# A change to a kernel

A Trainium2 kernel in raw Bass. Each change is traced through the code before it is run; then its result is given, and at the end why.

## The inputs

From the reference program:

~~~python
D_MODEL = 1024
BATCH = 1
SEQ = 256
DEPTH = 2
HEAD_DIM = 64
SB_HEADS = 8
DIFF_HEADS = 4
SB_WIDTH = SB_HEADS * HEAD_DIM
DIFF_QK_WIDTH = DIFF_HEADS * 2 * HEAD_DIM
DIFF_VDIM = 2 * HEAD_DIM
DIFF_WIDTH = DIFF_HEADS * DIFF_VDIM
MIX_WIDTH = SB_WIDTH + DIFF_WIDTH
QKV_WIDTH = 3 * SB_WIDTH + 2 * DIFF_QK_WIDTH + DIFF_WIDTH
SPLITS = [SB_WIDTH, 2 * SB_WIDTH, 3 * SB_WIDTH,
          3 * SB_WIDTH + DIFF_QK_WIDTH, 3 * SB_WIDTH + 2 * DIFF_QK_WIDTH]
Q_BLOCK = 128
N_BUCKETS = 32
MAX_DISTANCE = 128
D_FF_DENSE = 2816
N_EXPERTS = 8
TOP_K = 2
D_FF_EXPERT = 3584
MOE_BLOCK = 128
N_DENSE = (DEPTH + 1) // 2
N_MOE = DEPTH // 2
NORM_EPS = 1e-6
kernel_name = "hybrid_stickbreak_diffattn_moe"
_drawn_inputs = setup_inputs
def setup_inputs(seed: int = 0) -> dict:
    key = jax.random.key(seed)
    ks = jax.random.split(key, 24)
    f32 = jnp.float32
    nrm = lambda k, shape, s: jax.random.normal(k, shape, f32) * s
    gain = lambda k, shape: 1.0 + 0.02 * jax.random.normal(k, shape, f32)
    return {
        "x": jax.random.normal(ks[0], (BATCH, SEQ, D_MODEL), f32),
        "w_in": nrm(ks[1], (DEPTH, D_MODEL, QKV_WIDTH), D_MODEL ** -0.5),
        "w_out": nrm(ks[2], (DEPTH, MIX_WIDTH, D_MODEL), MIX_WIDTH ** -0.5),
        "attn_norm": gain(ks[3], (DEPTH, D_MODEL)),
        "ffn_norm": gain(ks[4], (DEPTH, D_MODEL)),
        "sb_out_norm": gain(ks[5], (DEPTH, HEAD_DIM)),
        "diff_subln": gain(ks[6], (DEPTH, DIFF_VDIM)),
        "lambda_q1": nrm(ks[7], (DEPTH, HEAD_DIM), 0.1),
        "lambda_k1": nrm(ks[8], (DEPTH, HEAD_DIM), 0.1),
        "lambda_q2": nrm(ks[9], (DEPTH, HEAD_DIM), 0.1),
        "lambda_k2": nrm(ks[10], (DEPTH, HEAD_DIM), 0.1),
        "rel_bias": nrm(ks[11], (N_BUCKETS, DIFF_HEADS), 0.5),
        "dense_w_gate": nrm(ks[12], (N_DENSE, D_MODEL, D_FF_DENSE), D_MODEL ** -0.5),
        "dense_w_up": nrm(ks[13], (N_DENSE, D_MODEL, D_FF_DENSE), D_MODEL ** -0.5),
        "dense_w_down": nrm(ks[14], (N_DENSE, D_FF_DENSE, D_MODEL), D_FF_DENSE ** -0.5),
        "router_w": nrm(ks[15], (N_MOE, D_MODEL, N_EXPERTS), D_MODEL ** -0.5),
        "expert_w_gate": nrm(ks[16], (N_MOE, N_EXPERTS, D_MODEL, D_FF_EXPERT), D_MODEL ** -0.5),
        "expert_w_up": nrm(ks[17], (N_MOE, N_EXPERTS, D_MODEL, D_FF_EXPERT), D_MODEL ** -0.5),
        "expert_w_down": nrm(ks[18], (N_MOE, N_EXPERTS, D_FF_EXPERT, D_MODEL), D_FF_EXPERT ** -0.5),
        "final_norm": gain(ks[19], (D_MODEL,)),
    }
def setup_inputs(seed=0):
    import zlib
    import numpy as np
    out = dict(_drawn_inputs(seed))
    spreads = {}
    factors = {'lambda_q2': 3.016, 'final_norm': 2.843}
    for name, (base, spread) in spreads.items():
        noise = np.random.default_rng([zlib.crc32(name.encode()), seed]).standard_normal(out[name].shape)
        drawn = base * np.exp(spread * noise) if base else spread * noise
        out[name] = __import__('jax').numpy.asarray(drawn.astype(out[name].dtype))
    for name, factor in factors.items():
        out[name] = (out[name] * factor).astype(out[name].dtype)
    return out
~~~

## The kernel

This version passes the check below. Parts that the changes do not touch are left out, as marked.

~~~python
from contextlib import ExitStack
import math
import numpy as np
import concourse.bass as bass
from concourse import mybir
F32 = mybir.dt.float32
F32R = mybir.dt.float32r
BF16 = mybir.dt.bfloat16
I32 = mybir.dt.int32
ALU = mybir.AluOpType
ACT = mybir.ActivationFunctionType
AX = mybir.AxisListType
P = 128
D = 1024
S = 256
TT = S // P
KT = D // P
DEPTH = 2
SB_HEADS, DF_HEADS, HD = 8, 4, 64
# ... lines 20 to 22 left out
FE = 3584
NE = 8
EPS = 1e-6
CH = 512
# ... lines 27 to 34 left out
E_CH = FE // CH
PROJ = 12
WOUT = 4
DENSE_GU = 4 * D_FULL + 2
DENSE_DN = FD * D // (P * PIECE)
LAYER1 = PROJ + WOUT + DENSE_GU + DENSE_DN
MOE0 = LAYER1 + PROJ + WOUT
# ... lines 42 to 45 left out
TAB = MAX_BLOCKS + 1
# ... lines 47 to 90 left out
def build(nc, x, w_in, w_out, attn_norm, ffn_norm, sb_out_norm, diff_subln, lambda_q1, lambda_k1,
          lambda_q2, lambda_k2, rel_bias, dense_w_gate, dense_w_up, dense_w_down, router_w,
          expert_w_gate, expert_w_up, expert_w_down, final_norm, consts, out):
    with ExitStack() as ctx:
        def sb(name, shape, dt=F32, stack=ctx):
            return stack.enter_context(nc.sbuf_tensor(name, shape, dt))
        def sem(name):
            return ctx.enter_context(nc.semaphore(name))
# ... lines 99 to 101 left out
        xs = sb("xs", [P, TT, D])
        hn = sb("hn", [P, TT, D])
        gain = sb("gain", [P, D])
# ... lines 105 to 110 left out
        row_ss, row_ln, row_rstd, row_fine, row_var, row_tmp = (
            sb(n, [P, TT]) for n in ("row_ss", "row_ln", "row_rstd", "row_fine", "row_var", "row_tmp"))
        head_ss, head_ln, head_rstd, head_fine, head_var, head_tmp = (
            sb(n, [P, 16]) for n in ("head_ss", "head_ln", "head_rstd", "head_fine", "head_var", "head_tmp"))
        nlam = sb("nlam", [P, DEPTH])
        bias = sb("bias", [P, DF_HEADS, S])
        ps = ctx.enter_context(nc.psum_tensor("ps", [P, 8, 512], F32))
# ... lines 118 to 120 left out
        with ExitStack() as phase:
# ... lines 122 to 140 left out
            with ExitStack() as early:
# ... lines 142 to 147 left out
                vrow = sb("vrow", [DF_HEADS, 384], F32, early)
                flip = sb("flip", [P, P], F32, early)
                norm_rows = sb("norm_rows", [2 * DEPTH * KT, P], F32, early)
# ... lines 151 to 159 left out
        with ExitStack() as phase:
# ... lines 161 to 164 left out
            y_of = se("y_of", [P, 2, TT, D])
            ye_hi = se("ye_hi", [P, D], F32R)
# ... lines 167 to 171 left out
            onehotT = se("onehotT", [P, TT, P], F32R)
            he_hi = se("he_hi", [P, 2, 4, P], F32R)
            he_lo = se("he_lo", [P, 2, 4, P], F32R)
            ye_lo = se("ye_lo", [P, D], F32R)
# ... lines 176 to 203 left out
            gate = se("gate", [P, TT, TAB])
# ... lines 205 to 209 left out
            nbi = se("nbi", [P, 1], I32)
        x_rows = nc.dram_tensor("x_rows", (MAX_BLOCKS * P, D), F32, kind="Internal").ap()
# ... lines 212 to 217 stand in the diff
        neg_one = cst[:, C_NONE:C_NONE + P]
        ones = cst[:, C_ONE:C_ONE + P]
        iota = cst[:, C_IOTA:C_IOTA + P]
        raw_in = [sem(f"raw_in{i}") for i in range(RAW)]
        hi_ready, lo_ready, piece_used = sem("hi_ready"), sem("lo_ready"), sem("piece_used")
        x_in = [sem("x_in0"), sem("x_in1")]
# ... lines 224 to 230 stand in the diff
        xg_done, rows_scaled, rw_ready = sem("xg_done"), sem("rows_scaled"), sem("rw_ready")
        x_c0 = [sem("x_c0_0"), sem("x_c0_1")]
        x_done, tile0_done = [sem("x_done0"), sem("x_done1")], sem("tile0_done")
        c0_done = sem("c0_done")
        eps_done, row_rstd_done = sem("eps_done"), sem("row_rstd_done")
        row_ss_done = sem("row_ss_done")
        ss_done, head_sums, head_rstd_done, sb_rows = (sem(n) for n in ("ss_done", "head_sums", "head_rstd_done", "sb_rows"))
        rows_done = [sem("rows_done0"), sem("rows_done1")]
        t_done, t_hi, t_lo = sem("t_done"), sem("t_hi"), sem("t_lo")
        q_df_saved, k_df_saved, q_sb_saved, k_sb_saved, v_sb_saved = (
            sem(n) for n in ("q_df_saved", "k_df_saved", "q_sb_saved", "k_sb_saved", "v_sb_saved"))
        z_done, absz_done, ln_done, sp_done, spm_done, tri_done, a_done, am_done, pv_done = (
            sem(n) for n in ("z_done", "absz_done", "ln_done", "sp_done", "spm_done", "tri_done", "a_done", "am_done", "pv_done"))
        z0_done, zd0_done, v_df_saved = sem("z0_done"), sem("zd0_done"), sem("v_df_saved")
        sbo_saved = sem("sbo_saved")
        zd_done, mx_done, e_done, w_done, wt_done, wt_saved, pvd_done = (
            sem(n) for n in ("zd_done", "mx_done", "e_done", "w_done", "wt_done", "wt_saved", "pvd_done"))
        lam_sum, lam_exp = sem("lam_sum"), sem("lam_exp")
        vrow_mm, vrow_done, scratch_done, bias_in = sem("vrow_mm"), sem("vrow_done"), sem("scratch_done"), sem("bias_in")
        bias_mm, bias_done = sem("bias_mm"), sem("bias_done")
        silu_done, hid_done, hT_turned, hT_hi_done, hT_lo_done = (
            sem(n) for n in ("silu_done", "hid_done", "hT_turned", "hT_hi_done", "hT_lo_done"))
        rT_done, rT_last, lg_done, gap_done, ge_done, chosen_done, pos_done, tab_done = (
            sem(n) for n in ("rT_done", "rT_last", "lg_done", "gap_done", "ge_done", "chosen_done", "pos_done", "tab_done"))
# ... lines 255 to 261 stand in the diff
            sem(n) for n in ("zero_set", "zeroed", "dest_done", "x_sent", "xrow_in"))
        y_saved, y_sent, row_done, row_kept = (sem(n) for n in ("y_saved", "y_sent", "row_done", "row_kept"))
        y_got = [[sem(f"y_got{i}{t}") for t in range(TT)] for i in range(2)]
        out_rows, out_sent = sem("out_rows"), sem("out_sent")
        dve_chain, act_chain = sem("dve_chain"), sem("act_chain")
        win_v = [w_in[l].rearrange("(k p) n -> p k n", p=P) for l in range(DEPTH)]
# ... lines 268 to 296 left out
        ORDER = expert_pieces()
        assert len(ORDER) == PER_BLOCK and PER_BLOCK % RAW == 0 and PER_BLOCK % SPL == 0
        AT = {k: i for i, k in enumerate(ORDER)}
# ... lines 300 to 302 left out
        def nth(n, b=None):
            return n if b is None else b * PER_BLOCK + n
        def split_hi(act, n, b=None):
            act.wait_ge(raw_in[n % RAW], landed(n, b))
            if n >= SPL:
                act.wait_ge(piece_used, nth(n - SPL + 1, b))
            width = PIECE if b is not None or n > 0 else PIECE // 2
            nc.scalar.activation(w_hi[:, n % SPL, 0:width], raw[:, n % RAW, 0:width], ACT.Copy).then_inc(hi_ready, 1)
        def split_lo(dve, n, b=None):
            dve.wait_ge(hi_ready, nth(n + 1, b))
            nc.vector.tensor_tensor(w_lo[:, n % SPL, :], raw[:, n % RAW, :],
                                    w_hi[:, n % SPL, :].bitcast(F32), ALU.subtract).then_inc(lo_ready, 1)
# ... lines 315 to 318 left out
        def _(sp):
# ... lines 320 to 350 left out
            def load_block(b, e, first=False, last_block=False):
                before, after = (None, 1) if first else (b - 1, b + 1)
                for i, (kind, c, h) in enumerate(ORDER):
                    if i == Y_STORE and not first:
                        sp.wait_ge(y_saved, b)
                        sp.dma_start(y_blocks[bass.ds(before, 1)].rearrange("b p d -> (b p) d"), yrow[:]).then_inc(y_sent, 16)
                    if i == X_LOAD and not last_block:
                        if first:
                            sp.wait_ge(x_sent, 16 * 2 * TT)
                        else:
                            sp.wait_ge(y_sent, b * 16)
                        sp.wait_ge(ga_done, b * 2 + 2)
                        sp.dma_start(xrow[:], x_blocks[bass.ds(after, 1)].rearrange("b p d -> (b p) d")).then_inc(xrow_in, 16)
                    if kind == "down":
                        src = edown_v[e, :, 4 * c + 2 * h:4 * c + 2 * h + 2, :]
                    else:
                        src = (egate_v if kind == "gate" else eup_v)[e, :, 4 * h:4 * h + 4, c * CH:c * CH + CH]
                    load(MOE0 + i, src.rearrange("e p k n -> (e p) k n"), b)
            load_block(0, slice(0, 1), first=True)
            sp.wait_ge(tab_done, 1)
            final = sp.value_load(nbi[0:1, 0:1], min_val=3, max_val=MAX_BLOCKS - 1)
            with sp.Fori(1, final) as b:
# ... lines 373 to 389 stand in the diff
                    last = nc.gpsimd.affine_select(out=v, in_=v, compare_op=ALU.is_gt, fill=0.0, base=0,
                                                   pattern=[[0, 2], [1, P]], channel_multiplier=-1)
                return last
            for l in range(DEPTH):
# ... lines 394 to 407 left out
                if l == 0:
                    pool.wait_ge(x_done[1], 1)
# ... lines 410 to 432 left out
        def _(pe):
            def add(o, stationary, moving, start=False, stop=False):
                return pe.matmul(o, stationary, moving, start=start, stop=stop, skip_group_check=True)
            def keep_running(count, bank):
                for i in range(count):
                    pe.matmul(ps[:, bank, 0:P], ident, ident, start=True, stop=True, skip_group_check=True)
            def high(n, b=None):
                pe.wait_ge(hi_ready, nth(n + 1, b))
                return w_hi[:, n % SPL, :]
            def low(n, b=None):
                pe.wait_ge(lo_ready, nth(n + 1, b))
                return w_lo[:, n % SPL, :]
            def columns_out(n, bank, half, turn_others=None):
                def out_tile(ct):
                    return ps[:, bank + ct // 2, (ct % 2) * S:(ct % 2) * S + S]
                def part(w, k, ct):
                    return w[:, k * CH + ct * P:k * CH + ct * P + P]
                hi = high(n)
# ... lines 451 to 461 left out
                lo = low(n)
# ... lines 463 to 465 left out
                last.then_inc(piece_used, 1)
            def rows_out(n, bank, half, ends=False, opens=0, tiles=range(TT)):
                hi = high(n)
                for t in tiles:
# ... lines 470 to 474 left out
                    lo = low(n)
# ... lines 476 to 479 left out
                if t == TT - 1:
                    last.then_inc(piece_used, 1)
            def turn_rows(pairs):
                for t in range(TT):
                    for i, j in enumerate(pairs):
                        for q in range(2):
                            last = pe.transpose(ps[:, 6 + i, (2 * q + t) * P:(2 * q + t) * P + P],
# ... lines 487 to 494 stand in the diff
                        pe.wait_ge(x_c0[t], m)
                    else:
                        pe.wait_ge(x_done[t], m)
                    for i, j in enumerate(pairs):
                        for q in range(2):
                            last = pe.transpose(ps[:, bank + i, (2 * q + t) * P:(2 * q + t) * P + P],
                                                xs[:, t, (2 * j + q) * P:(2 * j + q) * P + P], ident)
# ... lines 502 to 512 stand in the diff
                    turn_x(2 * l, (2, 3))
                def columns(i, bank):
                    columns_out(n0 + i, bank, i % 2, turn_second if l > 0 and i == 0 else None)
                def rows_of(i, bank, tiles=range(TT)):
                    rows_out(n0 + i, bank, i % 2, tiles=tiles)
# ... lines 518 to 529 left out
                def add_stays(g):
                    pe.wait_ge(spm_done, PAIRS * l + g + 1)
                    for m in range(2):
                        bank = ps[:, (2, 4)[g % 2] + m, :]
                        pe.matmul(bank[:, 0:ZW], neg_tri, spl[:, g % 2, m, :], start=False, stop=False, skip_group_check=True)
                        last = pe.matmul(bank[:, P:S], neg_one, spl[:, g % 2, m, S:ZW], start=False, stop=True,
                                         skip_group_check=True)
# ... lines 537 to 546 left out
                def scores(h):
                    if h >= 1:
                        pe.wait_ge(mx_done, STEPS * l + 2 * h)
                    for t in range(TT):
                        for c in range(2):
                            q = qk_df[HD * c:HD * c + HD, h, t * P:t * P + P]
                            k = qk_df[HD * c:HD * c + HD, 4 + h, 0:P * (t + 1)]
                            last = pe.matmul(ps[:, 4 + c, S * t:S * t + P * (t + 1)], q, k, start=True, stop=True,
                                             skip_group_check=True)
# ... lines 556 to 586 left out
                pe.matmul(ps[:, 6, 0:S], ones, diag[:].rearrange("p t k -> p (t k)"), start=True, stop=True,
                          skip_group_check=True).then_inc(rB_spread, 1)
# ... lines 589 to 649 left out
                def w_out(i, tiles=range(TT), ends=False):
                    rows_out(n0 + PROJ + i, 2 + 2 * (i % 2), 1 - i // 2, ends, 1, tiles)
                pe.wait_ge(t_lo, 12 * l + 6)
                pe.wait_ge(a_done, PAIRS * l + 3)
# ... lines 654 to 662 stand in the diff
                turn_x(2 * l + 1, (0, 1))
                w_out(3, (1,))
                if l == 0:
                    def turn_dense(n):
                        pe.wait_ge(hid_done, n + 1)
                        width = CH if n < D_FULL else D_REST
# ... lines 669 to 673 left out
                    def rest_out(n, bank):
                        hi, lo = high(n), low(n)
# ... lines 676 to 682 left out
                        last.then_inc(piece_used, 1)
# ... lines 684 to 707 left out
                    def down_hi(i, c, t):
                        hi, at = high(PROJ + WOUT + DENSE_GU + i), slice(t * P, t * P + P)
# ... lines 710 to 713 left out
                    def down_lo(i, c, t):
                        lo, at = low(PROJ + WOUT + DENSE_GU + i), slice(t * P, t * P + P)
# ... lines 716 to 720 left out
                    for i in range(DENSE_DN - 2):
# ... lines 722 to 729 left out
                        last.then_inc(piece_used, 1)
                    pe.wait_ge(hT_lo_done, D_FULL + 1)
                    for c in range(2):
                        for t in range(TT):
# ... lines 734 to 737 left out
                            if (c, t) == (1, 1):
                                last.then_inc(piece_used, 1)
# ... lines 740 to 743 left out
                            elif c == 0:
                                last.then_inc(c0_done, 1)
                            else:
                                last.then_inc(piece_used, 1)
            def logits(k):
                for t in range(TT):
# ... lines 750 to 761 stand in the diff
            pe.wait_ge(rT_last, 1)
            logits(6)
            logits(7).then_inc(lg_done, 1)
            keep_running(6, 7)
            pe.wait_ge(chosen_done, 1)
            pe.matmul(ps[:, 6, 0:NE], counts[:, 0, :], chosen[:, 0, :], start=True, stop=True, skip_group_check=True)
# ... lines 768 to 770 left out
            pe.matmul(ps[:, 6, 2 * NE:3 * NE], counts[:, 1, :], chosen[:, 1, :], start=False, stop=True,
                      skip_group_check=True).then_inc(pos_done, 1)
# ... lines 773 to 779 left out
            def gather():
                keep_running(4, 7)
                pe.wait_ge(hot_ready, 1)
                for j in range(2):
                    for q in range(4):
                        k = 4 * j + q
                        for t in range(TT):
# ... lines 787 to 797 stand in the diff
                    n = MOE0 + AT[(kind, c, half)]
                    hi = high(n, b)
                    if kind == "gate" and c == 0:
                        pe.wait_ge(ga_lo, b * 2 + half + 1)
                    o = ps[:, (0 if kind == "gate" else 2) + c % 2, :]
# ... lines 803 to 806 left out
                    lo = low(n, b)
                    for k in range(4):
                        last = add(o, xe_hi[:, 4 * half + k, :], lo[:, k * CH:k * CH + CH], stop=(half == 1 and k == 3))
                    last.then_inc(piece_used, 1)
                def turn_hidden(c):
                    pe.wait_ge(ehid_done, b * E_CH + c + 1)
# ... lines 813 to 815 left out
                def expert_down(c, half):
                    n = MOE0 + AT[("down", c, half)]
                    hi = high(n, b)
                    if half == 0:
                        pe.wait_ge(eh_lo, b * E_CH + c + 1)
# ... lines 821 to 824 left out
                    for f in range(2):
                        for o in range(2):
                            add(ps[:, 4 + o, :], he_lo[:, c % 2, 2 * half + f, :], hi[:, f * D + o * CH:f * D + o * CH + CH])
                    lo = low(n, b)
                    for f in range(2):
                        for o in range(2):
# ... lines 831 to 836 stand in the diff
                        expert_in("gate", c, 1)
                    if 0 < c < E_CH:
                        turn_hidden(c - 1)
                    if c == 2 and last_block:
                        pe.wait_ge(last_hot, 1)
                        for t in range(TT):
                            last = pe.transpose(ps[:, 6, t * P:t * P + P], hot32[:, t, :], ident)
                        last.then_inc(hot_t, 1)
                    if c == E_CH - 1 and not last_block:
                        turn_gathered(b)
                    if c < E_CH:
                        expert_in("up", c, 0)
# ... lines 849 to 855 stand in the diff
                        expert_down(c - 1, 1)
            gather()
            expert_block(0, True)
            pe.wait_ge(tab_done, 1)
            final = pe.value_load(nbi[0:1, 0:1], min_val=3, max_val=MAX_BLOCKS - 1)
# ... lines 861 to 875 stand in the diff
                ins.then_inc(act_chain, 1)
                act.wait_ge(act_chain, steps[0])
            def copy(dst, src, scale=1.0):
                return nc.scalar.activation(dst, src, ACT.Copy, scale=scale)
            def both(banks):
                return banks.rearrange("p a s -> p (a s)")
            def inverse_root(dst, ln, sums, size):
                link(nc.scalar.activation(ln, sums, ACT.Ln, scale=1.0 / size, bias=eps[:, 0:1]))
                return nc.scalar.activation(dst, ln, ACT.Exp, scale=-0.5)
            def square_rows(m, t, junk):
                if m == 0:
                    act.wait_ge(x_in[t], 16)
                else:
                    act.wait_ge(x_done[t], m)
                nc.scalar.activation(junk, xs[:, t, :], ACT.Square, accum_out=row_ss[:, t:t + 1]).then_inc(row_ss_done, 1)
            def row_norms(m):
                for t in range(TT):
                    square_rows(m, t, hn[:, t, :])
                row_root(m)
            def row_root(m):
                act.wait_ge(row_ss_done, TT * (m + 1))
                inverse_root(row_rstd[:], row_ln[:], row_ss[:], D).then_inc(row_rstd_done, 1)
            def turned(r, pairs, scale, bank=6, place=0):
                for i, j in enumerate(pairs):
                    act.wait_ge(t_done, 4 * r + place + i + 1)
                    copy(both(aT_hi[:, 2 * j:2 * j + 2, :]), ps[:, bank + i, :], scale).then_inc(t_hi, 1)
# ... lines 902 to 909 left out
            def router_rows(pairs):
                for i, j in enumerate(pairs):
                    act.wait_ge(t_done, 4 * 5 + j + 1)
                    copy(both(rT[:, 2 * j:2 * j + 2, :]), ps[:, 6 + i, :]).then_inc(rT_done, 1)
            nc.scalar.preload_act_table_set("natural_log_exp_and_others")
            for l in range(DEPTH):
                n0 = LAYER1 * l
                if l == 0:
                    act.wait_ge(eps_done, 1)
                    act.wait_ge(gT_saved, 1)
                    turned_x(0, (0, 1), 4)
# ... lines 921 to 928 stand in the diff
                    row_norms(2)
                    turned_x(3, (2, 3))
                    split_hi(act, n0 + 2)
                def stay_logs(g):
# ... lines 933 to 935 left out
                    nc.scalar.activation(a, a, ACT.Ln, bias=1.0).then_inc(ln_done, 1)
                def weights(g):
                    act.wait_ge(tri_done, PAIRS * l + g + 1)
                    bank = (2, 4)[g % 2]
                    nc.scalar.activation(att[:, g], ps[:, bank:bank + 2, 0:ZW], ACT.Exp).then_inc(a_done, 1)
# ... lines 941 to 1010 left out
                if l == 0:
# ... lines 1012 to 1025 left out
                    def keep_hidden(n):
                        act.wait_ge(hT_turned, n + 1)
                        copy(both(hT_hi[:, 4 * n:4 * n + chunk(n) // S, :]),
                             both(ps[:, 4 * (n % 2):4 * (n % 2) + 2, :])[:, 0:chunk(n)]).then_inc(hT_hi_done, 1)
# ... lines 1030 to 1043 left out
                    split_hi(act, g + 5)
                    keep_hidden(D_FULL)
                    for i in range(g + 6, LAYER1 + 1):
                        split_hi(act, i)
                    nc.scalar.preload_act_table_set("natural_log_exp_and_others")
# ... lines 1049 to 1058 stand in the diff
            def scale_rows():
                act.wait_ge(ga_done, 2)
                act.wait_ge(r_done, 4)
                for t in range(TT):
                    copy(hn[:, t, :], hn[:, t, :], row_fine[:, t:t + 1]).then_inc(rows_scaled, 1)
            def gathered(count):
# ... lines 1065 to 1073 stand in the diff
            def expert_block(b, first, last_block=False):
                def hi_of(kind, c, half):
                    if not (first and AT[(kind, c, half)] < SPL):
                        split_hi(act, MOE0 + AT[(kind, c, half)], b)
                def silu(c):
                    act.wait_ge(piece_used, nth(MOE0 + AT[("up", c, 1)] + 1, b))
                    nc.scalar.activation(sil[:, c % 2, :], ps[:, c % 2, :], ACT.Silu).then_inc(esilu_done, 1)
                for c in range(E_CH + 1):
# ... lines 1082 to 1096 left out
                    if c > 0:
                        act.wait_ge(et_done, b * E_CH + c)
                        copy(both(he_hi[:, (c - 1) % 2]), ps[:, 7, :]).then_inc(eh_hi, 1)
# ... lines 1100 to 1109 left out
            final = act.value_load(nbi[0:1, 0:1], min_val=3, max_val=MAX_BLOCKS - 1)
            with act.Fori(1, final) as b:
                expert_block(b, False)
# ... lines 1113 to 1124 stand in the diff
            def link(ins):
                steps[0] += 1
                ins.then_inc(dve_chain, 1)
                dve.wait_ge(dve_chain, steps[0])
            V = nc.vector
            def both(banks):
                return banks.rearrange("p a s -> p (a s)")
            def mean_square(v, sums, size):
                return V.tensor_scalar(v, sums, 1.0 / size, EPS, ALU.mult, ALU.add)
            def refine(fine, y, v, tmp):
                link(V.scalar_tensor_tensor(out=tmp, in0=y, scalar=-0.5, in1=y, op0=ALU.mult, op1=ALU.mult))
                link(V.tensor_tensor(fine, tmp, v, ALU.mult))
                return V.scalar_tensor_tensor(out=fine, in0=fine, scalar=1.5, in1=y, op0=ALU.add, op1=ALU.mult)
            def root(m):
                dve.wait_ge(row_ss_done, TT * (m + 1))
                link(mean_square(row_var[:], row_ss[:], D))
# ... lines 1141 to 1156 stand in the diff
            def turned(r, pairs, gain_column, place=0):
                for i, j in enumerate(pairs):
                    dve.wait_ge(t_hi, 4 * r + place + i + 1)
                    low_part(both(aT_lo[:, 2 * j:2 * j + 2, :]), ps[:, 6 + i, :], gain_column,
                             both(aT_hi[:, 2 * j:2 * j + 2, :])).then_inc(t_lo, 1)
# ... lines 1162 to 1170 left out
            def add_half(m, c, t):
# ... lines 1172 to 1174 left out
                elif c == 1:
                    dve.wait_ge(piece_used, end)
                elif m == 2:
                    dve.wait_ge(c0_done, 1)
                else:
                    dve.wait_ge(piece_used, end - 1)
                xv = xs[:, t, c * CH:c * CH + CH]
                V.tensor_tensor(xv, xv, ps[:, (0 if m == 2 else 2) + 2 * c + t, :], ALU.add).then_inc((x_c0, x_done)[c][t], 1)
            V.memset(eps[:], EPS).then_inc(eps_done, 1)
            dve.wait_ge(gT_turned, 1)
            V.tensor_copy(gT[:].rearrange("p m k -> p (m k)"), ps[:, 3, 0:2 * DEPTH * KT]).then_inc(gT_saved, 1)
            dve.wait_ge(gT_saved, 1)
            for l in range(DEPTH):
                n0 = LAYER1 * l
                if l == 0:
                    turned_x(0, (0, 1), 4)
                    dve.wait_ge(raw_in[0], 16)
                    V.tensor_copy(w_hi[:, 0, PIECE // 2:PIECE], raw[:, 0, PIECE // 2:PIECE]).then_inc(second_half, 1)
                    dve.wait_ge(second_half, 1)
# ... lines 1194 to 1204 stand in the diff
                    bank = (2, 4)[g % 2]
                    V.tensor_scalar(ab[:, g % 2].bitcast(I32), ps[:, bank:bank + 2, 0:ZW].bitcast(I32), SIGN, None,
# ... lines 1207 to 1216 left out
                def scores(s):
# ... lines 1218 to 1220 left out
                    dve.wait_ge(zd_done, DF_HEADS * l + h + 1)
                    dve.wait_ge(zd0_done, DF_HEADS * l + h + 1)
# ... lines 1223 to 1236 left out
                def rows(c0, t, n_heads):
                    return hn[:, t, c0:c0 + HALF].rearrange("p (h d) -> p h d", h=n_heads)
# ... lines 1239 to 1247 stand in the diff
                r_columns = rB[:].unsqueeze(1).to_broadcast([P, 4, S])
                def four(banks):
                    return both(banks).rearrange("p (i s) -> p i s", s=S)
                split_lo(dve, n0 + 4)
# ... lines 1252 to 1260 left out
                dve.wait_ge(piece_used, n0 + 4)
                V.tensor_tensor(qk_df[:, 4:8, :], four(ps[:, 2:4, :]), r_columns, ALU.mult).then_inc(k_df_saved, 1)
                split_lo(dve, n0 + 6)
                if l == 0:
                    dve.wait_ge(bias_mm, 1)
                    V.tensor_copy(bias[:].rearrange("p h k -> p (h k)"), both(ps[:, 6:8, :])).then_inc(bias_done, 1)
# ... lines 1267 to 1392 left out
            def with_gain(t):
                return V.tensor_tensor(hn[:, t, :], xs[:, t, :], gain[:], ALU.mult)
            V.tensor_copy(counts[:].rearrange("p a k -> p (a k)"), cst[:, C_TRIS:C_TRIS + 2 * P])
            split_lo(dve, MOE0 + 1)
            add_half(3, 1, 0)
            dve.wait_ge(gain_in, 16)
            dve.wait_ge(x_done[0], 3)
# ... lines 1400 to 1408 stand in the diff
                return a.unsqueeze(2).to_broadcast([P, TT, NE])
            dve.wait_ge(lg_done, 1)
# ... lines 1411 to 1432 left out
            link(V.tensor_tensor(dm[:], m2[:], m1[:], ALU.subtract))
            V.tensor_tensor(dm[:], dm[:], row_fine[:], ALU.mult).then_inc(gap_done, 1)
            link(V.tensor_scalar(posm0[:].rearrange("p t e -> p (t e)"), ps[:, 6, 0:TT * NE], NOT_CHOSEN, None, ALU.add))
# ... lines 1436 to 1442 stand in the diff
                link(V.reciprocal(g1[:], dn[:]))
                link(V.tensor_tensor(g2[:], ed[:], g1[:], ALU.mult))
# ... lines 1445 to 1489 left out
            def gathered(halves_before):
                for j in range(2):
# ... lines 1492 to 1504 stand in the diff
                        split_lo(dve, MOE0 + AT[(kind, c, half)], b)
                for c in range(E_CH + 1):
                    if c < E_CH:
                        lo_of("gate", c, 0)
                    if c < 2:
                        lo_of("gate", c, 1)
                    if c > 0:
                        dve.wait_ge(esilu_done, b * E_CH + c)
# ... lines 1513 to 1521 left out
                    if c > 0:
                        dve.wait_ge(eh_hi, b * E_CH + c)
                        V.tensor_tensor(both(he_lo[:, (c - 1) % 2]), ps[:, 7, :], both(he_hi[:, (c - 1) % 2]).bitcast(F32),
                                        ALU.subtract).then_inc(eh_lo, 1)
# ... lines 1526 to 1529 left out
                    if c == 2 and last_block:
                        dve.wait_ge(hot_t, 1)
                        V.tensor_copy(onehotT[:].rearrange("p t s -> p (t s)"), ps[:, 6, 0:TT * P]).then_inc(hot_saved, 1)
# ... lines 1533 to 1545 left out
                    if 0 < c < E_CH:
                        lo_of("down", c - 1, 0)
                    if c > 0:
                        lo_of("down", c - 1, 1)
# ... lines 1550 to 1555 stand in the diff
            with dve.Fori(1, final) as b:
# ... lines 1557 to 1567 stand in the diff
def kernel(**inputs):
    import concourse.bacc as bacc
    from concourse.bass_utils import run_bass_kernel_spmd
# ... lines 1571 to 1578 left out
~~~

## The check

Each version is built for the chip and then run in the instruction-level simulator with its race detector on. The run must end, and the outputs must be finite and agree with the reference within bounds. A version can fail by a data race, a semaphore race, a deadlock, NaN or inf, wrong values, a read of memory that it has not written, or a refusal by the build. The simulator fills memory that was never written with NaN and refuses most reads of bytes that still belong to an earlier tile. The race detector takes semaphore waits and drains, with what follows from them, as order. Queue order serves between TensorE's matmuls and transposes, except in the row-tile case below; on another engine it does not order a compute instruction's write after an earlier compute instruction's read, whatever the distance. It also counts as data races, when nothing orders them, two engines on one PSUM bank and 32-partition quadrant, reads included; two matmuls from different row tiles of one tiling mode into one bank and quadrant; and two Pool instructions in which different Q7 cores both read or both write the same 16 partitions, the cores being counted from each operand's start partition. A wait on an engine's compute instruction covers its earlier compute instructions. Most reads of SBUF or PSUM bytes last written under another tensor's name are refused, padding included.

## Change 1, to the kernel above

~~~diff
--- before.py
+++ after.py
@@ -212,6 +212,7 @@
         y_rows = nc.dram_tensor("y_rows", (MAX_BLOCKS * P, D), F32, kind="Internal").ap()
         scratch = nc.dram_tensor("bias_scratch", (DF_HEADS, 384), F32, kind="Internal").ap()
         x_blocks = x_rows.rearrange("(b p) d -> b p d", p=P)
+        row_s0, row_v0 = head_ss[:, 0:TT], head_var[:, 0:TT]
         y_blocks = y_rows.rearrange("(b p) d -> b p d", p=P)
         ident = cst[:, C_ID:C_ID + P]
         neg_tri = cst[:, C_NTRI:C_NTRI + P]
@@ -224,7 +225,8 @@
         cst_in, small_in, lam_ld, bkt_in = (sem(n) for n in ("cst_in", "small_in", "lam_ld", "bkt_in"))
         ident_in = sem("ident_in")
         rw_in = sem("rw_in")
-        gain_in, norms_in, gT_turned, gT_saved = (sem(n) for n in ("gain_in", "norms_in", "gT_turned", "gT_saved"))
+        gain_in, norms_in, ffn_rows_in = sem("gain_in"), sem("norms_in"), sem("ffn_rows_in")
+        gT_turned, gT_saved = sem("gT_turned"), sem("gT_saved")
         gC_turned, gC_saved = sem("gC_turned"), sem("gC_saved")
         second_half = sem("second_half")
         r_done, diag_done, rB_spread, rB_saved = (sem(n) for n in ("r_done", "diag_done", "rB_spread", "rB_saved"))
@@ -255,7 +257,8 @@
         ga_done, ga_hi, ga_lo = sem("ga_done"), sem("ga_hi"), sem("ga_lo")
         esilu_done, ehid_done, et_done, eh_hi, eh_lo = (
             sem(n) for n in ("esilu_done", "ehid_done", "et_done", "eh_hi", "eh_lo"))
-        y_hi, y_lo = sem("y_hi"), sem("y_lo")
+        y_first, y_hi, y_lo = sem("y_first"), sem("y_hi"), sem("y_lo")
+        v0_done, out0_done = sem("v0_done"), sem("out0_done")
         sc_done = [sem("sc_done0"), sem("sc_done1")]
         hot_t, hot_saved, hot_ready, last_hot = (sem(n) for n in ("hot_t", "hot_saved", "hot_ready", "last_hot"))
         zero_set, zeroed, dest_done, x_sent, xrow_in = (
@@ -373,17 +376,17 @@
                 load_block(b, bass.ds(sp.value_load(ebi[0:1, bass.ds(b, 1)], min_val=0, max_val=NE - 1), 1))
             load_block(final, bass.ds(sp.value_load(ebi[0:1, bass.ds(final, 1)], min_val=0, max_val=NE - 1), 1),
                        last_block=True)
-            for t in range(TT):
-                sp.wait_ge(out_rows, t + 1)
-                sp.dma_start(out[0, t * P:t * P + P, :], hn[:, t, :]).then_inc(out_sent, 16)
+            sp.wait_ge(out0_done, 1)
+            sp.dma_start(out[0, 0:P, :], hn[:, 0, :]).then_inc(out_sent, 16)
             sp.wait_ge(out_sent, 16 * TT)
         @block.gpsimd
         def _(pool):
-            pool.dma_start(gain[:], ffn_norm[DEPTH - 1].partition_broadcast(P)).then_inc(gain_in, 16)
+            pool.dma_start(norm_rows[DEPTH * KT:2 * DEPTH * KT, :], ffn_norm.rearrange("l (k p) -> (l k) p", p=P)).then_inc(ffn_rows_in, 16)
             pool.wait_ge(vrow_done, 1)
             pool.dma_start(scratch, vrow[:]).then_inc(scratch_done, 16)
             pool.wait_ge(scratch_done, 16)
             pool.dma_start(bias_up, bass.AP(scratch.tensor, 0, [[1, P], [384, DF_HEADS], [1, S]])).then_inc(bias_in, 16)
+            pool.dma_start(gain[:], ffn_norm[DEPTH - 1].partition_broadcast(P)).then_inc(gain_in, 16)
             def causal(tile, parity):
                 for h in range(2):
                     v = tile[:, parity, h].rearrange("p (a q) -> p a q", q=P)[:, 0:3:2, :]
@@ -487,8 +490,8 @@
                                                 hn[:, t, (2 * j + q) * P:(2 * j + q) * P + P], ident)
                         if t == TT - 1:
                             last.then_inc(t_done, 1)
-            def turn_x(m, pairs, bank=6):
-                for t in range(TT):
+            def turn_x(m, pairs, bank=6, tiles=range(TT)):
+                for t in tiles:
                     if m == 0:
                         pe.wait_ge(x_in[t], 16)
                     elif pairs == (0, 1):
@@ -502,11 +505,11 @@
                         if t == TT - 1:
                             last.then_inc(t_done, 1)
             pe.wait_ge(ident_in, 16)
+            turn_x(0, (0, 1, 2, 3), 4)
+            pe.wait_ge(norms_in, 16)
+            pe.wait_ge(ffn_rows_in, 16)
+            pe.transpose(ps[:, 3, 0:2 * DEPTH * KT], norm_rows[:], ident[0:2 * DEPTH * KT, 0:2 * DEPTH * KT]).then_inc(gT_turned, 1)
             keep_running(8, 0)
-            pe.wait_ge(norms_in, 32)
-            pe.transpose(ps[:, 3, 0:2 * DEPTH * KT], norm_rows[:], ident[0:2 * DEPTH * KT, 0:2 * DEPTH * KT]).then_inc(gT_turned, 1)
-            turn_x(0, (0, 1, 2, 3), 4)
-            keep_running(16, 0)
             for l in range(DEPTH):
                 n0 = LAYER1 * l
                 def turn_second():
@@ -654,9 +657,10 @@
                 w_out(0, (0,))
                 values(3)
                 w_out(0, (1,))
-                w_out(1)
+                w_out(1, (0,))
                 pe.wait_ge(sb_rows, TT * (l + 1))
                 turn_rows((0, 1))
+                w_out(1, (1,))
                 pe.wait_ge(t_lo, 12 * l + 8)
                 w_out(2, ends=True)
                 w_out(3, (0,), ends=True)
@@ -750,12 +754,14 @@
                     last = pe.matmul(ps[:, 0, t * NE:t * NE + NE], rT[:, k, t * P:t * P + P], rw[:, k, :],
                                      start=(t == 0 and k == 0), stop=(k == KT - 1), skip_group_check=True)
                 return last
+            pe.wait_ge(rT_done, 2)
+            turn_x(2 * DEPTH - 1, (2, 3), tiles=(0,))
             pe.wait_ge(rw_ready, 1)
-            pe.wait_ge(rT_done, 2)
-            for k in range(4):
-                logits(k)
-            keep_running(6, 1)
-            turn_x(2 * DEPTH - 1, (2, 3))
+            logits(0)
+            logits(1)
+            turn_x(2 * DEPTH - 1, (2, 3), tiles=(1,))
+            logits(2)
+            logits(3)
             pe.wait_ge(rT_done, 3)
             for k in (4, 5):
                 logits(k)
@@ -787,11 +793,10 @@
                             last = pe.matmul(ps[:, 1 + 2 * j, q * P:q * P + P], hn[:, t, k * P:k * P + P],
                                              hot32[:, t, :], start=(t == 0), stop=(t == TT - 1), skip_group_check=True)
                     last.then_inc(ga_done, 1)
-            def scatter(t, bank=6):
-                for c in range(2):
-                    for part in (ye_hi, ye_lo):
-                        last = pe.matmul(ps[:, bank + c, :], onehotT[:, t, :], part[:, c * CH:c * CH + CH],
-                                         start=(part is ye_hi), stop=(part is ye_lo), skip_group_check=True)
+            def scatter(t, o):
+                for part in (ye_hi, ye_lo):
+                    last = pe.matmul(ps[:, (6, 0)[t] + o, :], onehotT[:, t, :], part[:, o * CH:o * CH + CH],
+                                     start=(part is ye_hi), stop=(part is ye_lo), skip_group_check=True)
                 last.then_inc(sc_done[t], 1)
             def expert_block(b, first, last_block=False):
                 def expert_in(kind, c, half):
@@ -831,6 +836,23 @@
                             last = add(ps[:, 4 + o, :], he_hi[:, c % 2, 2 * half + f, :],
                                        lo[:, f * D + o * CH:f * D + o * CH + CH], stop=(c == E_CH - 1 and half == 1 and f == 1))
                     last.then_inc(piece_used, 1)
+                def down_by_columns(c):
+                    pe.wait_ge(eh_lo, b * E_CH + c + 1)
+                    for o in range(2):
+                        for half in range(2):
+                            n = MOE0 + AT[("down", c, half)]
+                            hi = high(n, b)
+                            for rows in (he_hi, he_lo):
+                                for f in range(2):
+                                    add(ps[:, 4 + o, :], rows[:, c % 2, 2 * half + f, :], hi[:, f * D + o * CH:f * D + o * CH + CH])
+                            lo = low(n, b)
+                            for f in range(2):
+                                last = add(ps[:, 4 + o, :], he_hi[:, c % 2, 2 * half + f, :],
+                                           lo[:, f * D + o * CH:f * D + o * CH + CH], stop=(half == 1 and f == 1))
+                            if o == 1:
+                                last.then_inc(piece_used, 1)
+                        if o == 0:
+                            last.then_inc(y_first, 1)
                 for c in range(E_CH + 1):
                     if c < E_CH:
                         expert_in("gate", c, 0)
@@ -849,7 +871,9 @@
                         expert_in("up", c, 1)
                     if c == 1 and not first:
                         pe.wait_ge(y_saved, b)
-                    if c > 0:
+                    if c == E_CH and last_block:
+                        down_by_columns(c - 1)
+                    elif c > 0:
                         expert_down(c - 1, 0)
                         if c == E_CH - 1:
                             turn_hidden(c)
@@ -861,15 +885,15 @@
             with pe.Fori(1, final) as b:
                 expert_block(b, False)
             expert_block(final, False, last_block=True)
-            pe.wait_ge(y_lo, 1)
             pe.wait_ge(hot_saved, 1)
-            scatter(0)
-            scatter(1, 0)
+            for o in range(2):
+                pe.wait_ge(y_lo, o + 1)
+                for t in range(TT):
+                    scatter(t, o)
         @block.scalar
         def _(act):
             act.dma_start(cst[:, C_ID:C_ID + P], consts[:, C_ID:C_ID + P]).then_inc(ident_in, 16)
             act.dma_start(norm_rows[0:DEPTH * KT, :], attn_norm.rearrange("l (k p) -> (l k) p", p=P)).then_inc(norms_in, 16)
-            act.dma_start(norm_rows[DEPTH * KT:2 * DEPTH * KT, :], ffn_norm.rearrange("l (k p) -> (l k) p", p=P)).then_inc(norms_in, 16)
             steps = [0]
             def link(ins):
                 steps[0] += 1
@@ -921,8 +945,8 @@
                     split_hi(act, 0)
                     turned_x(0, (2, 3), 6)
                     split_hi(act, 1)
+                    row_norms(0)
                     split_hi(act, 2)
-                    row_norms(0)
                 else:
                     turned_x(3, (0, 1))
                     split_hi(act, n0 + 1)
@@ -1049,10 +1073,10 @@
             junk = [tile[:].rearrange("p a n -> p (a n)") for tile in (sil, hid)]
             router_rows((0, 1))
             square_rows(3, 0, junk[0])
-            split_hi(act, MOE0 + 2)
             router_rows((2,))
             square_rows(3, 1, junk[1])
             row_root(3)
+            split_hi(act, MOE0 + 2)
             act.wait_ge(gap_done, 1)
             nc.scalar.activation(ed[:], dm[:], ACT.Exp).then_inc(ge_done, 1)
             nc.scalar.preload_act_table(ACT.Silu)
@@ -1065,9 +1089,8 @@
                 for j in range(2):
                     act.wait_ge(ga_done, (count - 1) * 2 + j + 1)
                     copy(both(xe_hi[:, 4 * j:4 * j + 4, :]), ps[:, 1 + 2 * j, :]).then_inc(ga_hi, 1)
-            def output_hi(b):
-                act.wait_ge(piece_used, nth(MOE0, b))
-                copy(ye_hi[:], both(ps[:, 4:6, :])).then_inc(y_hi, 1)
+            def output_hi(o):
+                copy(ye_hi[:, o * CH:o * CH + CH], ps[:, 4 + o, :]).then_inc(y_hi, 1)
             def output_rows(b):
                 act.wait_ge(piece_used, nth(MOE0, b))
                 copy(yrow[:], both(ps[:, 4:6, :])).then_inc(y_saved, 1)
@@ -1113,12 +1136,31 @@
             expert_block(final, False, last_block=True)
             blocks = final + 1
             nc.scalar.preload_act_table_set("natural_log_exp_and_others")
-            output_hi(blocks)
+            act.wait_ge(y_first, 1)
+            output_hi(0)
+            act.wait_ge(piece_used, nth(MOE0, blocks))
+            output_hi(1)
+            def square_half(c, t, sums):
+                half = slice(c * CH, c * CH + CH)
+                act.wait_ge((x_c0, x_done)[c][t], 4)
+                nc.scalar.activation(y_of[:, 0, t, half], xs[:, t, half], ACT.Square,
+                                     accum_out=sums[:, t:t + 1]).then_inc(row_ss_done, 1)
             for t in range(TT):
-                square_rows(4, t, hn[:, t, :])
+                square_half(0, t, row_s0)
+            for t in range(TT):
+                square_half(1, t, row_ss)
+            act.wait_ge(v0_done, 1)
+            act.wait_ge(row_ss_done, TT * 6)
+            for t in range(TT):
                 one = slice(t, t + 1)
-                act.wait_ge(row_ss_done, TT * 4 + t + 1)
-                inverse_root(row_rstd[:, one], row_ln[:, one], row_ss[:, one], D).then_inc(row_rstd_done, 1)
+                last = nc.scalar.activation(row_ln[:, one], row_ss[:, one], ACT.Ln, scale=1.0 / D, bias=row_v0[:, one])
+            link(last)
+            nc.scalar.activation(row_rstd[:], row_ln[:], ACT.Exp, scale=-0.5).then_inc(row_rstd_done, 1)
+            act.wait_ge(r_done, 5)
+            act.wait_ge(xg_done, 2)
+            copy(hn[:, 0, :], hn[:, 0, :], row_fine[:, 0:1]).then_inc(out0_done, 1)
+            act.wait_ge(out_rows, 1)
+            act.dma_start(out[0, P:2 * P, :], hn[:, 1, :]).then_inc(out_sent, 16)
         @block.vector
         def _(dve):
             steps = [0]
@@ -1141,16 +1183,6 @@
                 dve.wait_ge(row_rstd_done, m + 1)
                 refine(row_fine[:], row_rstd[:], row_var[:], row_tmp[:]).then_inc(r_done, 1)
                 dve.wait_ge(r_done, m + 1)
-            def normalise_last(t):
-                one = slice(t, t + 1)
-                dve.wait_ge(row_ss_done, TT * 4 + t + 1)
-                link(mean_square(row_var[:, one], row_ss[:, one], D))
-                dve.wait_ge(row_rstd_done, 4 + t + 1)
-                link(refine(row_fine[:, one], row_rstd[:, one], row_var[:, one], row_tmp[:, one]))
-                if t == 0:
-                    dve.wait_ge(gain_in, 16 * 2)
-                V.scalar_tensor_tensor(out=hn[:, t, :], in0=xs[:, t, :], scalar=row_fine[:, t:t + 1],
-                                       in1=gain[:], op0=ALU.mult, op1=ALU.mult).then_inc(out_rows, 1)
             def low_part(out, source, gain_column, hi):
                 return V.scalar_tensor_tensor(out=out, in0=source, scalar=gain_column, in1=hi.bitcast(F32),
                                               op0=ALU.mult, op1=ALU.subtract)
@@ -1194,11 +1226,14 @@
                     split_lo(dve, 0)
                     turned_x(0, (2, 3), 6)
                     split_lo(dve, 1)
-                    split_lo(dve, 2)
                 root(2 * l)
                 for t in range(TT):
                     last = V.tensor_scalar(diag[:, t, :], ident, row_fine[:, t:t + 1], None, ALU.mult)
                 last.then_inc(diag_done, 1)
+                if l == 0:
+                    dve.wait_ge(vrow_mm, 1)
+                    V.tensor_copy(vrow[:], ps[0:DF_HEADS, 3, 0:384]).then_inc(vrow_done, 1)
+                    split_lo(dve, 2)
                 def minus_abs(g):
                     dve.wait_ge(z_done, PAIRS * l + g + 1)
                     dve.wait_ge(z0_done, PAIRS * l + g + 1)
@@ -1239,9 +1274,6 @@
                 def over_d(a, n_heads):
                     return a.unsqueeze(2).to_broadcast([P, n_heads, HALF // n_heads])
                 split_lo(dve, n0 + 3)
-                if l == 0:
-                    dve.wait_ge(vrow_mm, 1)
-                    V.tensor_copy(vrow[:], ps[0:DF_HEADS, 3, 0:384]).then_inc(vrow_done, 1)
                 dve.wait_ge(rB_spread, l + 1)
                 V.tensor_copy(rB[:], ps[:, 6, 0:S]).then_inc(rB_saved, 1)
                 dve.wait_ge(rB_saved, l + 1)
@@ -1400,9 +1432,9 @@
             with_gain(0)
             add_half(3, 1, 1)
             dve.wait_ge(x_done[1], 3)
-            with_gain(1).then_inc(xg_done, 1)
             dve.wait_ge(t_done, 4 * 5 + 4)
             V.tensor_copy(both(rT[:, 6:8, :]), ps[:, 7, :]).then_inc(rT_last, 1)
+            with_gain(1).then_inc(xg_done, 1)
             def row(a, width=NE):
                 return cst[:, a:a + width]
             def over_e(a):
@@ -1436,7 +1468,6 @@
             link(V.tensor_tensor(pm1[:], posm0[:], chosen[:], ALU.mult))
             link(V.tensor_scalar(posm[:], pm1[:], -NOT_CHOSEN, None, ALU.add))
             link(V.tensor_copy(cnt[:], ps[:, 6, TT * NE:TT * NE + NE]))
-            split_lo(dve, MOE0 + 2)
             def gates():
                 dve.wait_ge(ge_done, 1)
                 link(V.tensor_scalar(dn[:], ed[:], 1.0, None, ALU.add))
@@ -1492,13 +1523,15 @@
                     dve.wait_ge(ga_hi, halves_before + j + 1)
                     V.tensor_tensor(both(xe_lo[:, 4 * j:4 * j + 4, :]), ps[:, 1 + 2 * j, :],
                                     both(xe_hi[:, 4 * j:4 * j + 4, :]).bitcast(F32), ALU.subtract).then_inc(ga_lo, 1)
-            def output_lo():
-                dve.wait_ge(y_hi, 1)
-                V.tensor_tensor(ye_lo[:], both(ps[:, 4:6, :]), ye_hi[:].bitcast(F32), ALU.subtract).then_inc(y_lo, 1)
-            def add_back(b, t, bank=6):
-                dve.wait_ge(sc_done[t], 1)
-                return V.scalar_tensor_tensor(out=xs[:, t, :], in0=both(ps[:, bank:bank + 2, :]),
-                                              scalar=gate[:, t, bass.ds(b - 1, 1)], in1=xs[:, t, :], op0=ALU.mult, op1=ALU.add)
+            def output_lo(o):
+                dve.wait_ge(y_hi, o + 1)
+                half = slice(o * CH, o * CH + CH)
+                V.tensor_tensor(ye_lo[:, half], ps[:, 4 + o, :], ye_hi[:, half].bitcast(F32), ALU.subtract).then_inc(y_lo, 1)
+            def add_back(b, t, o):
+                dve.wait_ge(sc_done[t], o + 1)
+                half = slice(o * CH, o * CH + CH)
+                V.scalar_tensor_tensor(out=xs[:, t, half], in0=ps[:, (6, 0)[t] + o, :], scalar=gate[:, t, bass.ds(b - 1, 1)],
+                                       in1=xs[:, t, half], op0=ALU.mult, op1=ALU.add).then_inc((x_c0, x_done)[o][t], 1)
             def expert_block(b, first, last_block=False):
                 def lo_of(kind, c, half):
                     if not (first and AT[(kind, c, half)] < SPL):
@@ -1550,6 +1583,7 @@
                     if c == E_CH and not last_block:
                         gathered(b * 2 + 2)
             gathered(0)
+            split_lo(dve, MOE0 + 2)
             expert_block(0, True)
             dve.wait_ge(tab_done, 1)
             final = dve.value_load(nbi[0:1, 0:1], min_val=3, max_val=MAX_BLOCKS - 1)
@@ -1557,11 +1591,28 @@
                 expert_block(b, False)
             expert_block(final, False, last_block=True)
             blocks = final + 1
-            output_lo()
-            add_back(blocks, 0).then_inc(x_done[0], 1)
-            add_back(blocks, 1, 0).then_inc(x_done[1], 1)
-            for t in range(TT):
-                normalise_last(t)
+            output_lo(0)
+            add_back(blocks, 0, 0)
+            output_lo(1)
+            add_back(blocks, 1, 0)
+            add_back(blocks, 0, 1)
+            add_back(blocks, 1, 1)
+            dve.wait_ge(row_ss_done, TT * 5)
+            mean_square(row_v0, row_s0, D).then_inc(v0_done, 1)
+            dve.wait_ge(gain_in, 16 * 2)
+            dve.wait_ge(x_c0[0], 4)
+            dve.wait_ge(x_done[0], 4)
+            V.tensor_tensor(hn[:, 0, :], xs[:, 0, :], gain[:], ALU.mult).then_inc(xg_done, 1)
+            dve.wait_ge(v0_done, 1)
+            dve.wait_ge(row_ss_done, TT * 6)
+            link(V.scalar_tensor_tensor(out=row_var[:], in0=row_ss[:], scalar=1.0 / D, in1=row_v0, op0=ALU.mult, op1=ALU.add))
+            dve.wait_ge(row_rstd_done, 5)
+            refine(row_fine[:], row_rstd[:], row_var[:], row_tmp[:]).then_inc(r_done, 1)
+            dve.wait_ge(r_done, 5)
+            dve.wait_ge(x_c0[1], 4)
+            dve.wait_ge(x_done[1], 4)
+            V.scalar_tensor_tensor(out=hn[:, 1, :], in0=xs[:, 1, :], scalar=row_fine[:, 1:2],
+                                   in1=gain[:], op0=ALU.mult, op1=ALU.mult).then_inc(out_rows, 1)
 _INS = ["x", "w_in", "w_out", "attn_norm", "ffn_norm", "sb_out_norm", "diff_subln", "lambda_q1", "lambda_k1",
         "lambda_q2", "lambda_k2", "rel_bias", "dense_w_gate", "dense_w_up", "dense_w_down", "router_w",
         "expert_w_gate", "expert_w_up", "expert_w_down", "final_norm"]
~~~

### Trace

1. The diff, hunk by hunk.
 - `row_s0`, `row_v0` name columns 0:2 of `head_ss`, `head_var`.
 - `norms_in` is split, `ffn_rows_in` added; `y_first`, `v0_done`, `out0_done` added.
 - SP stores output tile 0 only; ACT stores tile 1.
 - Pool loads the ffn half of `norm_rows` first and `gain` after the bias DMA.
 - `turn_x` takes `tiles`; initial x transposes precede the gain transpose, and one warmup goes.
 - `w_out(1)` is split around `turn_rows((0, 1))`.
 - Router transposes (banks 6, 7) are split by tile around logits (bank 0).
 - `scatter`, `output_hi`, `output_lo`, `add_back` work per 512 columns, with `down_by_columns` in the last block.
 - `row_norms(0)`, the `vrow` copy, `with_gain(1)` and the splits of pieces 2 and MOE0+2 move.
 - The final norm uses half sums, `y_of` as junk and one root.

2. Startup. ACT writes `norm_rows` rows 0:16 with `norms_in` 16; Pool writes rows 16:32 with `ffn_rows_in` 16. PE waits both before reading all 32 rows. `turn_x(0, (0, 1, 2, 3), 4)` fills banks 4 to 7 after each `x_in[t]`, and needs only `ident_in`. Its readers wait for `gT_saved`, which needs the two small DMAs; none of those waits on the readers.

3. Does the earlier wait on `vrow_mm` deadlock DVE? DVE now does low splits 0 and 1, `root(0)`, `diag`, the wait, the copy, then split 2. The matmul line is left out. Bank 3 also holds pieces 2 and 3: `four(ps[:, 2:4, :])` is read after `piece_used` 4. The old copy stood before that read, and a vrow product issued after those pieces began would spoil them. Thus it comes before piece 2 and can need at most low pieces 0 and 1, already made. `root(0)` needs ACT's `row_norms(0)`, now before high split 2, whose inputs are `x_in` and `eps`. No cycle follows from these lines.

4. Gain order. Pool issues the first `gain` load later, but DVE waits `gain_in` 16 before `with_gain(0)`. The final load is left out; its count 32 is waited at the end. `xg_done` reaches 1 after both old readers of `gain`, since a wait on DVE's later instruction covers its earlier one.

5. Output projection. `w_out(1, (0,))` uses bank 4 and tile 1 bank 5, both with half 1, which is `aT` columns 4 to 7. `turn_rows((0, 1))` writes banks 6 and 7, and its consumers write `aT` columns 0 to 3. Overlap with the remaining tile 1 product is disjoint. Could the delayed `piece_used` block `sb_rows`? The ACT and DVE lines there are left out. A high split waits for piece n-SPL, and nothing printed puts such a wait ahead of `sb_rows`.

6. Router. PE waits `rT_done` 2 before reusing banks 6, 7. Tile 0 needs `x_done[0]` 3; tile 1 needs `x_done[1]` 3. Only tile 1 increments `t_done`, giving 23 and 24. ACT reads bank 6 at 23 while PE may write bank 7, a separate bank. DVE reads bank 7 at 24. Logits use bank 0, whereas `add_half(3, ...)` reads banks 2 to 5. `rw_ready` precedes `logits(0)`. `with_gain(1)` moves behind `rT_last`; neither operand changes.

7. Piece MOE0+2. ACT makes its high part after `row_root(3)`, DVE its low part after `gathered(0)`. Does `gathered(0)` depend on it? It waits `ga_hi`, from ACT, from `ga_done`, from the gather, from `hot_ready`. No printed link reads w_lo piece MOE0+2. The first block still skips it in `lo_of`, so `lo_ready` keeps its count and order.

8. Last down product. At c=7, `down_by_columns(6)` waits `eh_lo` b*7+7. For o=0 it takes high and low of both halves into bank 4, then `y_first`. For o=1 it uses bank 5 and increments `piece_used` once per half, two in all. With 7*4+7*2 = 42 pieces, these are the last two. Holding both needs two slots; `lo_of("down", c - 1, 0)` and `(c - 1, 1)` are adjacent, and DVE's starting pieces 0, 1, 2 before the expert block show SPL at least 3. Half 1's split waits for a piece before half 0, so there is no cycle. All six terms per column half remain.

9. Scatter. ACT reads bank 4 after `y_first` while PE writes bank 5; bank 5 is read after the full `piece_used`. `y_hi` is 1 then 2, and `y_lo` follows. Scatter banks are 6, 0, 7, 1. Bank 6 is released by `hot_saved`, bank 7 by `eh_lo`, banks 0 and 1 by `ehid_done`. DVE reads 6 while PE may write 0; it waits `sc_done[t]` o+1 each time. PE finishes both o=0 scatters before needing `y_lo` 2, and DVE needs only the first of them before `output_lo(1)`. The loop closes without a cycle.

10. Squares. `with_gain(0)` after `x_done[0]` 3 fixes the old count at 3, so 4 is the new add for both semaphores. ACT reads half 0 after `x_c0[t]` 4 and half 1 after `x_done[t]` 4. Is `y_of` still being read when used as junk? Its additions to `xs` in the last block are left out; any DVE reader is earlier than the add and is covered. For the DVE adds' own order, `y_first` follows PE's `low` of the last piece, which follows DVE's last split. That chain persists despite the earlier signal.

11. Root. `row_ss_done` was 8; half sums take it to 10 and 12. DVE waits 10, writes `row_v0` = s0/D + EPS, `v0_done`. ACT waits `v0_done` and 12, then Ln(row_ss/D + row_v0) per tile: correct. `link(last)` covers both Ln, Exp gives `row_rstd_done` 5. DVE forms the same variance, links it, waits 5, refines to `r_done` 5. The head columns are written by ACT and DVE in this phase before use, under their own names.

12. Output. DVE writes `hn[:, 0, :]` after `gain_in` 32, `x_c0[0]` 4 and `x_done[0]` 4. Earlier row DMAs out of `hn` are ordered: SP waits `x_sent` before loads the final products depend on. ACT waits `r_done` 5 and `xg_done` 2, scales tile 0, and SP waits `out0_done`. Tile 1 gets both x waits and `out_rows` 1 before ACT's DMA. The two stores raise `out_sent` to 32, the sum SP awaits. Each DMA is HWDGE SBUF to DRAM.

13. Weighing. No fault is established. The riskiest new access is ACT's read of bank 4 before the last product ends; `last.then_inc(y_first, 1)` after every o=0 matmul closes it, with bank 5 separate. The unseen `vrow_mm` position and split order near `sb_rows` leave some risk of a hang. The forecast is a pass.

Verdict before the run: it passes the check (chance of passing: 83 in 100).

### Result

The version passed the check. It also gave the right result on a Trainium2 chip.

## Why change 1 passed

A near version failed with a data race:

~~~text
PsumBankConflict: PSUM bank conflict (core 0): PE WRITE(ps) and the earlier Activation READ(ps) both use PSUM bank 6, partitions 0-31, and nothing orders them: the earlier instruction is Activation instruction #223 and engine PE is only synchronized with Activation instructions through #222.
Prior Instruction I-6473 : ACT Activation wait:S[t_done]>=21 out=[dt.float32@rT_set:[[2048, 128], [1, 512]]] in=[dt.float32@ps_set+3072:[[4096, 128], [1, 512]], 0, 1, 0] func=ActivationFunctionType.Copy  update:S[rT_done]++1
[cut]
~~~

From that version to this one:

~~~diff
--- before.py
+++ after.py
@@ -755,7 +755,7 @@
                                      start=(t == 0 and k == 0), stop=(k == KT - 1), skip_group_check=True)
                 return last
+            pe.wait_ge(rT_done, 2)
             turn_x(2 * DEPTH - 1, (2, 3), tiles=(0,))
             pe.wait_ge(rw_ready, 1)
-            pe.wait_ge(rT_done, 2)
             logits(0)
             logits(1)
~~~

The tightest place is the reuse of bank 6 in the router part. `router_rows((0, 1))` has ACT read bank 6 at `t_done` 21 and bank 7 at 22, each copy raising `rT_done`. The change moves tile 0's `turn_x(2 * DEPTH - 1, (2, 3), tiles=(0,))` ahead of the logits, and it writes those same banks 6 and 7. Here `pe.wait_ge(rT_done, 2)` stands before it, so both reads are over.

The near version has that wait only after the transposes. Its message names the pair: a PE write and Activation #223, waiting on `t_done>=21`, reading `ps_set+3072`, which is 6 * 512, bank 6. PE was ordered only through #222. The remaining wait inside `turn_x`, `x_done[0]` at 3, is raised by DVE and did not order that ACT read. Before the change, the wait on `rT_done` preceded the logits and the whole `turn_x`, so it protected the same write.

The deciding rule is the bank rule of the check, that two engines on one PSUM bank and quadrant need an order. The Trainium skill's PSUM page says such a collision is a hardware error on the chip too. This version also gave the right result on a chip; the near version on a chip is not run.

The trace in hindsight. Step 6 decided it: "PE waits `rT_done` 2 before reusing banks 6, 7", the order whose loss the near version's message reports. The closing step instead called the bank 4 read behind `y_first` the riskiest access; that read is also ordered.

Step 8 is false in part: "`lo_of("down", c - 1, 0)` and `(c - 1, 1)` are adjacent". For c = 7 the guard `0 < c < E_CH` excludes the first, so half 0's low split of the last chunk is in left-out lines.

Step 3 on the place of the vrow matmul, step 5 on `sb_rows` and step 4 on the final gain load rest on left-out lines. The pass settles the hang doubts of steps 3 and 5 for the simulator, and the chip run gave the right result.

To carry over. When a TensorE write into a PSUM bank is moved earlier, check that the wait for the other engine's last read of that bank moves ahead of it too; a wait on the write's own inputs need not cover that read.
